# A change to a kernel

A Trainium2 kernel in raw Bass. Each change is traced through the code before it is run; then its result is given, and at the end why.

## The inputs

From the reference program:

~~~python
D_MODEL = 1024
BATCH = 1
SEQ = 1024
DEPTH = 1
DEC_BATCH = 8
DEC_SEQ = 8
PAST_LEN = 8192
PAGE_SIZE = 128
BRANCH_W = D_MODEL // 2
S5_W = BRANCH_W
S5_GROUP = 16
S5_GROUPS = S5_W // S5_GROUP
S5_STATE = 64
S5_DT_MIN = 1e-3
S5_DT_MAX = 1e-1
RWKV_W = BRANCH_W
RWKV_HEAD = 64
RWKV_HEADS = RWKV_W // RWKV_HEAD
DECAY_RANK = 64
ICLR_RANK = 64
GN_EPS = 64e-5
POOL_W = BRANCH_W
POOL_WINDOWS = (2, 4, 8, 16)
POOL_GROUPS = len(POOL_WINDOWS)
POOL_GW = POOL_W // POOL_GROUPS
POOL_BUF = max(POOL_WINDOWS) - 1
N_BRANCH = 3
RWKV_SHIFT_W = 3 * RWKV_W + DECAY_RANK + ICLR_RANK
IN_SIZES = (S5_W, S5_W, RWKV_SHIFT_W, RWKV_W, POOL_W, POOL_W, N_BRANCH * D_MODEL)
IN_W = sum(IN_SIZES)
IN_SPLITS = tuple(int(o) for o in np.cumsum(IN_SIZES)[:-1])
RWKV_SPLITS = tuple(int(o) for o in np.cumsum((RWKV_W, RWKV_W, RWKV_W, DECAY_RANK)))
NORM_EPS = 1e-6
kernel_name = "hybrid_s5_rwkv7_pool_gated_decoder_step"
~~~

The reference program's inputs, by name, type and shape:

~~~text
x_prompt: float32 [1, 1024, 1024]
x_sample: float32 [8, 8, 1024]
state_s5_re: float32 [1, 8, 32, 64]
state_s5_im: float32 [1, 8, 32, 64]
state_rwkv: float32 [1, 8, 8, 64, 64]
state_shift: float32 [1, 8, 1664]
state_pool: float32 [1, 8, 15, 512]
norm_pre: float32 [1, 1024]
norm_post: float32 [1, 1024]
w_in: float32 [1, 1024, 7296]
s5_lam_re: float32 [1, 32, 64]
s5_lam_im: float32 [1, 32, 64]
s5_log_dt: float32 [1, 32]
s5_b_re: float32 [1, 32, 64, 16]
s5_b_im: float32 [1, 32, 64, 16]
s5_c_re: float32 [1, 32, 16, 64]
s5_c_im: float32 [1, 32, 16, 64]
s5_d: float32 [1, 512]
s5_w_glu: float32 [1, 512, 512]
rwkv_mu: float32 [1, 1664]
rwkv_w0: float32 [1, 512]
rwkv_w_w2: float32 [1, 64, 512]
rwkv_a0: float32 [1, 512]
rwkv_w_a2: float32 [1, 64, 512]
rwkv_k_k: float32 [1, 512]
rwkv_k_a: float32 [1, 512]
rwkv_r_k: float32 [1, 8, 64]
rwkv_gn_w: float32 [1, 512]
rwkv_gn_b: float32 [1, 512]
pool_w: float32 [1, 4, 128, 128]
pool_scale: float32 [1, 512]
w_up_s5: float32 [1, 512, 1024]
w_up_rwkv: float32 [1, 512, 1024]
w_up_pool: float32 [1, 512, 1024]
w_o: float32 [1, 1024, 1024]
~~~

## The kernel

This version passes the check below. Parts that the changes do not touch are left out, as marked.

~~~python
from contextlib import ExitStack
import numpy as np
import concourse.bass as bass
from concourse import mybir
ALU = mybir.AluOpType
ACT = mybir.ActivationFunctionType
AX = mybir.AxisListType
F32 = mybir.dt.float32
F32R = mybir.dt.float32r
P = 128
D = 1024
KT = D // P
SEQ = 1024
NB, NS = 8, 8
# ... lines 15 to 17 left out
H, HD = 8, 64
C = 64
RB = 13
G, GC = 32, 16
# ... lines 22 to 26 left out
TILES = SEQ // P
# ... lines 28 to 31 left out
DEC = 0.6065306597126334
# ... lines 33 to 41 left out
VAT, _n = {}, 0
for _name, _k in VECS:
    VAT[_name] = (_n, _k)
    _n += _k
NVEC = _n
# ... lines 47 to 49 left out
    def after(self, ins):
        ins.then_inc(self.sem, 1)
        self.n += 1
    def wait(self, back=0):
# ... lines 54 to 75 left out
class Setup:
    def __init__(self, nc, io, e, ctx):
        sem = lambda n: ctx.enter_context(nc.semaphore(n))
        self.io, self.e = io, e
        self.rows = ctx.enter_context(nc.sbuf_tensor("vec_rows", [NVEC, P], F32))
        self.shift = ctx.enter_context(nc.sbuf_tensor("shift_rows", [NB, RB * P], F32))
        self.ps = ctx.enter_context(nc.psum_tensor("setup_ps", [P, 512], F32))
        self.ps2 = ctx.enter_context(nc.psum_tensor("setup_ps2", [P, 512], F32))
        self.loaded, self.masks, self.flipped, self.made = sem("setup_loaded"), sem("setup_masks"), sem("setup_flipped"), sem("setup_made")
    def sync(self, sp):
        io, e, rows, shift, loaded = self.io, self.e, self.rows, self.shift, self.loaded
# ... lines 87 to 89 left out
        for name, (at, k) in VAT.items():
# ... lines 91 to 96 left out
        ch = Chain(pool, masks)
        def select(out, base, pattern, mult, fill=0.0, op=ALU.is_ge):
# ... lines 99 to 109 left out
        for h0 in (0, C):
# ... lines 111 to 118 left out
        for h0 in (0, C):
# ... lines 120 to 122 left out
        for h0 in (0, C):
# ... lines 124 to 134 left out
    def tensor(self, pe):
        e, rows, shift, ps, ps2, loaded, flipped = self.e, self.rows, self.shift, self.ps, self.ps2, self.loaded, self.flipped
# ... lines 137 to 144 left out
        ch = Chain(dve, made)
# ... lines 146 to 149 left out
        at = VAT["k_a"][0]
        ch.after(dve.tensor_scalar(e.one_minus_ka[:, :], e.vec[:, at:at + 4], -1.0, 1.0, ALU.mult, ALU.add))
        ch.wait()
def phase_norm(nc, io, e):
    with ExitStack() as ctx:
        sem = lambda n: ctx.enter_context(nc.semaphore(n))
# ... lines 156 to 159 left out
        ssum, root, rstd = sb("ssum", [P, 9]), sb("root", [P, 9]), sb("rstd", [P, 9])
        ps = [ctx.enter_context(nc.psum_tensor(f"hT{i}", [P, 512], F32)) for i in range(4)]
# ... lines 162 to 247 left out
def phase_project(nc, io, e):
    blocks, R = FIRST_BLOCKS, RW
    n_it = len(blocks) // R
    with ExitStack() as ctx:
        sem = lambda n: ctx.enter_context(nc.semaphore(n))
# ... lines 253 to 255 left out
        ps = [ctx.enter_context(nc.psum_tensor(f"proj_ps{i}", [P, 512], F32)) for i in range(R)]
# ... lines 257 to 260 left out
        par, par_stored = MakeParams(nc, io, ctx, st_ps, c_ps), sem("par_stored")
# ... lines 262 to 264 left out
        with nc.Block() as block:
# ... lines 266 to 297 left out
            def _(pe):
                def body(i, first):
                    for r in range(R):
                        pe.wait_ge(lo_done, i * R + (r + 1))
                        for c, (at, n) in enumerate(CH):
                            if not (first and r == 0):
                                pe.wait_ge(ev_done, i * (3 * R) + (3 * r + c - 2))
                            for k in range(KT):
                                mm = split_mm(pe, ps[c][:, 0:n], whi[:, r, k], wlo[:, r, k], e.h_hi[:, k, at:at + n],
                                              e.h_lo[:, k, at:at + n], k == 0, k == KT - 1)
                            mm.then_inc(mm_done, 1)
# ... lines 309 to 313 left out
            def _(act):
                def split(i, r):
                    act.wait_ge(w_loaded[r], (i + 1) * 16)
                    act.activation(whi[:, r], wst[:, r], ACT.Copy).then_inc(hi_done, 1)
                def body(i, first=False, last=False):
                    for r in range(R):
                        if not first:
                            act.wait_ge(stored[r], i * 16)
                        for c, (at, n) in enumerate(CH):
                            act.wait_ge(mm_done, i * (3 * R) + (3 * r + c + 1))
                            act.activation(out[:, r, 1 + at:1 + at + n], ps[c][:, 0:n], ACT.Copy).then_inc(ev_done, 1)
                        if not last:
                            split(i + 1, r)
                act.wait_ge(zero, R)
                body(0, first=True)
                par.scalar(act)
                with act.Fori(1, n_it - 1) as i:
                    body(i)
                body(n_it - 1, last=True)
# ... lines 333 to 341 stand in the diff
    def __init__(self, e, i, prompt):
        self.i, self.prompt = i, prompt
        self.T = P if prompt else NB * NS
        self.halves = (0, 1) if prompt else (0,)
        self.turned = slice(0, P) if prompt else slice(C, P)
        self.levels = 5 if prompt else 2
        self.strict = e.up_strict if prompt else e.s_strict
        self.incl = e.up_incl if prompt else e.s_incl
        self.keep = e.keep_p if prompt else e.keep_s
        self.step = C if prompt else NS
    def fv(self, t):
        return t[:, 0:4 * self.T].rearrange("p (b t) -> p b t", b=4)
def phase_rwkv(nc, io, e):
    with ExitStack() as ctx:
        sem = lambda n: nc.alloc_semaphore(name=n)
# ... lines 357 to 363 left out
        raw, feats = sb("raw", [P, RB, P + 1]), sb("beta_kappa_rho", [P, 3, 4 * P])
        pm_all = sb("pm", [P, 2 * RB * P + 3 * P])
        pms = [pm_all[:, n * RB * P:(n + 1) * RB * P].rearrange("p (r t) -> p r t", t=P) for n in range(2)]
# ... lines 367 to 374 stand in the diff
        o0 = yk
        ab, ak, rb, rk, tm, tt_, xm = (heads3(n) for n in ("ab_t", "ak_t", "rb_t", "rk_t", "t_m", "t_t", "x_m"))
        abm_all = sb("ab_levels", [P, 5, H, C])
        abm = [abm_all[:, n] for n in range(5)]
# ... lines 379 to 385 stand in the diff
        vzm = [abm_all[:, 2 * r:2 * r + 2].rearrange("p n h k -> p (n h k)").rearrange("p (o x k) -> p o x k", o=2, x=NB) for r in range(2)]
        kCs, vz = kCt, vt
        ar = pi.rearrange("p (b x z s) -> p b x z s", b=4, x=NB, z=2)
        zo = kk.rearrange("p (z q s) -> p z q s", z=2, s=NS)
        s_new = s0_rows.rearrange("p x b k -> p (x b k)").rearrange("p (b x k) -> p b x k", b=4, x=NB)
        Q = [ctx.enter_context(nc.psum_tensor(f"q{i}", [P, 512], F32)) for i in range(6)]
        ev = {n: sem("r_" + n) for n in (
            "raw_loaded", "pm", "shift", "tanh", "lora_mm", "gates", "sq", "ssq_mm", "floor", "root", "cs", "decay", "kf", "feat",
# ... lines 394 to 398 left out
        def vb(name, T, blocks=None):
# ... lines 400 to 403 left out
        def q4(q, cols=0):
# ... lines 405 to 409 left out
        with nc.Block() as block:
            @block.sync
            def _(sp):
# ... lines 413 to 458 left out
                sp.wait_ge(ev["y_stored"], 16 * (TILES + 1))
                sp.wait_ge(ev["so_out"], 16 * 16)
            @block.gpsimd
            def _(pool):
# ... lines 463 to 467 left out
                def body(t):
                    i, T = t.i, t.T
                    fv = t.fv
                    n_lo = [0]
                    def lo_next():
# ... lines 473 to 478 stand in the diff
                    pool.tensor_tensor(fv(bonus), fv(bonus), vb("r_k", t.T), ALU.mult).then_inc(ev["bonus"], 1)
                    lo_next()
                    pool.wait_ge(ev["t_init"], i + 1)
                    for n in range(1, t.levels):
                        pool.tensor_tensor(abm[n][0:T], ab[0:T], e.lv[0:T, n:n + 1, :].to_broadcast((T, H, C)), ALU.mult).then_inc(ev["abm"], 1)
                    lo_next()
                    lo_next()
                    lo_next()
                for i in range(TILES + 1):
                    body(Tile(e, i, i < TILES))
            @block.scalar
            def _(act):
                def hi(r, count_loaded):
                    act.wait_ge(fw_loaded[r], count_loaded)
                    act.activation(whi[:, r], wst[:, r], ACT.Copy).then_inc(fw_hi, 1)
# ... lines 494 to 499 stand in the diff
                    def evacuate(stage_name):
                        while done[0] < BEFORE[stage_name] // PIECES:
                            u = done[0]
                            r, (at, n) = (u // 3) % 2, CH[u % 3]
                            if not (t.first and u < 3):
                                act.wait_ge(f_stored[u % 3], (i * 4 + u // 3) * 16)
                            act.wait_ge(f_mm, i * 12 + (u + 1))
                            act.activation(stage[:, u % 3, 0:n], fps[u % 2][:, 0:n], ACT.Copy).then_inc(f_free, 1)
# ... lines 508 to 538 stand in the diff
                        if t.prompt:
                            d, rows = (vt, bCt, kCt)[q], slice(0, P)
                        else:
                            d, rows = (vz, kCs, kCs)[q], (slice(0, T), slice(T, P), slice(0, T))[q]
                        act.activation(d[rows], Q[bank][rows, :].rearrange("p (h k) -> p h k", h=H), ACT.Copy).then_inc(ev["turned_sb"], 1)
                    evacuate("T")
                    for q in range(2):
                        act.wait_ge(ev["tm_mm"], i * 2 + (q + 1))
                        act.activation(tm[0:T, 4 * q:4 * q + 4], q4(XB[q])[0:T], ACT.Copy).then_inc(ev["tm_sb"], 1)
                    for n in range(t.levels):
                        evacuate(f"X{n}")
                        for q in range(2):
                            act.wait_ge(ev["x_mm"], level_at(t, n, q))
                            act.activation(xm[t.turned, 4 * q:4 * q + 4], q4(XB[q])[t.turned], ACT.Copy).then_inc(ev["x_sb"], 1)
                    act.wait_ge(ev["y_mm"], i + 1)
                    act.activation(yk[t.turned], Q[3][t.turned, :].rearrange("p (h k) -> p h k", h=H), ACT.Copy).then_inc(ev["y_sb"], 1)
                    if not t.prompt:
                        evacuate("Z0")
                        act.wait_ge(ev["zo_mm"], 1)
                        act.activation(zo.rearrange("p z q s -> p q z s"), Q[1][:, :].rearrange("p (q z s) -> p q z s", z=2, s=NS), ACT.Copy).then_inc(ev["zo_sb"], 1)
                    for c in t.halves:
                        evacuate(f"W{c}")
                        rows = slice(C * c, C * c + C) if t.prompt else slice(T, P)
                        act.wait_ge(ev["tw_mm"], i * 2 + (c + 1))
                        d = nz if t.prompt else vz
                        act.activation(d[rows], Q[3][rows, :].rearrange("p (h k) -> p h k", h=H), ACT.Copy, scale=-1.0).then_inc(ev["nz_sb"], 1)
                    evacuate("S1")
                    if t.prompt:
# ... lines 567 to 574 stand in the diff
                    act.activation(groot[0:T, :], gvar[0:T, :], ACT.Sqrt, scale=1.0 / HD, bias=e.eps[0:T, 1:2]).then_inc(ev["groot"], 1)
                    if not t.prompt:
# ... lines 577 to 586 stand in the diff
                ch_sem = sem("r_vec_chain")
                ch = Chain(dve, ch_sem)
                tt = dve.tensor_tensor
                def shift(t, part):
                    i, T = t.i, t.T
                    pm, cur = pms[i % 2][:, :, 0:T], raw[:, :, 1:P + 1] if t.prompt else raw[:, :, 0:T]
                    if part == 0:
                        dve.wait_ge(ev["raw_loaded"], i * 16 + 16)
                        if t.prompt:
                            tt(pm, raw[:, :, 0:P], cur, ALU.subtract).then_inc(ev["shift"], 2)
                        else:
                            c4 = cur.rearrange("p r (b s) -> p r b s", s=NS)
                            d4 = pm.rearrange("p r (b s) -> p r b s", s=NS)
                            tt(d4[:, :, :, 1:NS], c4[:, :, :, 0:NS - 1], c4[:, :, :, 1:NS], ALU.subtract).then_inc(ev["shift"], 1)
                            tt(d4[:, :, :, 0], e.shiftT, c4[:, :, :, 0], ALU.subtract).then_inc(ev["shift"], 1)
                    elif part < 3:
                        rs = (slice(0, 7), slice(7, RB))[part - 1]
                        at = VAT["mu"][0]
                        mu = v[:, at + rs.start:at + rs.stop].rearrange("p (b o) -> p b o", o=1).to_broadcast((P, rs.stop - rs.start, T))
                        if part == 1:
                            dve.wait_ge(ev["shift"], i * 4 + 2)
                        tt(pm[:, rs], pm[:, rs], mu, ALU.mult).then_inc(ev["shift"], 1)
# ... lines 609 to 636 stand in the diff
                    ch.after(tt(kk[:, 0:4 * T], kk0[:, 0:4 * T], nr[:, 0:4 * T], ALU.mult))
                    ch.wait()
                    ch.after(tt(bb[:, 0:4 * T], kk[:, 0:4 * T], av[:, 0:4 * T], ALU.mult))
                    q4s = lambda x: x[:, 0:4 * T].rearrange("p (q s) -> p q s", s=step)
                    ch.after(tt(q4s(alpha)[:, :, 1:step], q4s(kk)[:, :, 1:step], q4s(pr)[:, :, 0:step - 1], ALU.mult))
                    ch.after(dve.tensor_copy(q4s(alpha)[:, :, 0:1], q4s(kk)[:, :, 0:1]))
                    ch.wait()
                    tt(beta[:, 0:4 * T], bb[:, 0:4 * T], pi[:, 0:4 * T], ALU.mult).then_inc(ev["feat"], 1)
                    dve.wait_ge(ev["feat"], i * 3 + 1)
# ... lines 646 to 651 stand in the diff
                    else:
                        tok = lambda x: fv(x).rearrange("p b (x s) -> p b x s", s=NS)
                        ch.after(dve.tensor_copy(ar[:, :, :, 0, :], tok(alpha)))
# ... lines 655 to 657 left out
                    def prod(n, par, rows):
# ... lines 659 to 661 left out
                    rows, rs = slice(0, T), t.turned
# ... lines 663 to 668 left out
                    tt(tt_[rs], tmp[rs], e.eye2[rs, :].rearrange("p (o t) -> p o t", o=1).to_broadcast((T, H, C)), ALU.add).then_inc(ev["t_init"], 1)
                    tt(abm[0][0:T], ab[0:T], e.lv[0:T, 0:1, :].to_broadcast((T, H, C)), ALU.mult).then_inc(ev["abm0"], 1)
                    for n, (dst, m) in enumerate(((ak, t.strict), (rk, t.incl), (rb, t.incl)), 1):
                        to = rows
                        if n == 3 and not t.prompt:
                            dst, to = rk, slice(T, P)
                        dve.wait_ge(ev["prod_mm"], i * 4 + (3, 3, 4)[n - 1])
                        ch.after(tt(half(dst[to], 0), prod(n, 0, to), mb(m, to), ALU.mult))
                        tt(half(dst[to], 1), prod(n, 1, to), mb(m, to), ALU.mult).then_inc(ev["prod_sb"], 1)
# ... lines 678 to 689 left out
                    for c in t.halves:
                        dve.wait_ge(ev["y_sb"], i + 1)
                        if t.prompt:
                            rc = slice(C * (1 - c), C * (1 - c) + C)
                            dve.wait_ge(ev["z0_mm"], i * 2 + (c + 1))
# ... lines 695 to 701 left out
                            tt(new, Q[5][:, 0:4 * HD].rearrange("p (b k) -> p b k", b=4), s_d, ALU.add).then_inc(ev["s_sb"], 1)
                            if c == 0:
                                dve.wait_ge(ev["s_sb"], i * 2 + 1)
                                ch.after(tt(s_d, s_b, end_of(1), ALU.mult))
                        else:
                            dve.wait_ge(ev["zo2_mm"], 1)
                            tt(w_[rs], Q[2][rs, :].rearrange("p (h k) -> p h k", h=H), yk[rs], ALU.add).then_inc(ev["w_sb"], 1)
                            dve.tensor_copy(nz[rows], Q[4][rows, :].rearrange("p (h k) -> p h k", h=H)).then_inc(ev["o0_sb"], 2)
                    def masked(b):
                        dve.wait_ge(ev["nz_sb"], 2 * TILES + 1)
# ... lines 712 to 715 left out
                            h = 2 * b + par
                            tt(vzm[b % 2][:, par], sel, vz[:, h:h + 1, :].to_broadcast((P, NB, HD)), ALU.mult).then_inc(ev["vzm"], 1)
                    def new_state(b):
# ... lines 719 to 725 stand in the diff
                    dve.wait_ge(ev["o0_sb"], i * 2 + 2)
                    dve.wait_ge(ev["o_mm"], i + 1)
                    b8 = lambda x: x[0:T, :].rearrange("p (h o) -> p h o", o=1).to_broadcast((T, H, HD))
                    ch.after(tt(o_sb[rows], Q[2][rows, :].rearrange("p (h k) -> p h k", h=H), (o0 if t.prompt else nz)[rows], ALU.add))
                    ch.wait()
                    ch.after(dve.tensor_reduce(gsum[0:T, :], o_sb[rows], AX.X, ALU.add))
# ... lines 732 to 734 left out
                    tt(cen[rows], o_sb[rows], b8(gneg), ALU.add).then_inc(ev["cen"], 1)
                    if not t.prompt:
                        new_state(0)
# ... lines 738 to 743 stand in the diff
                        new_state(2)
                        new_state(3)
                    dve.wait_ge(ev["groot"], i + 1)
# ... lines 747 to 768 stand in the diff
                    def fill(stage_name):
                        while issued[0] < BEFORE[stage_name]:
                            u, part = divmod(issued[0], PIECES)
                            r, (at, n) = (u // 3) % 2, CH[u % 3]
                            if part == 0:
                                if u % 3 == 0:
                                    pe.wait_ge(fw_lo, i * 4 + (u // 3 + 1))
                                pe.wait_ge(f_free, i * 12 + (u + 1))
                            for k in range(2 * part, 2 * part + 2):
                                mm = split_mm(pe, fps[u % 2][:, 0:n], whi[:, r, k], wlo[:, r, k], e.h_hi[:, k, at:at + n],
                                              e.h_lo[:, k, at:at + n], k == 0, k == KT - 1)
# ... lines 780 to 816 stand in the diff
                        if src is not None:
                            pe.wait_ge(ev["feat"], i * 3 + (q + 1))
                        for b in range(4):
                            s = pms[i % 2][:, 8 + b, 0:T] if src is None else fv(src)[:, b]
                            if q == 1 and not t.prompt:
                                mm = mm_(Q[bank][T:P, b * P:(b + 1) * P], s, e.ident, **one)
                            else:
                                mm = pe.transpose(Q[bank][0:T, b * P:(b + 1) * P], s, e.ident)
                        mm.then_inc(ev["turned"], 1)
                    for n, (l, r_) in enumerate(((beta, alpha), (kappa, alpha), (kappa, rho), (beta, rho))):
# ... lines 827 to 829 left out
                        def product(to, z):
                            for b in range(4):
                                for c in t.halves:
                                    for par in (0, 1):
                                        h0 = slice(HD * par, HD * par + HD)
# ... lines 835 to 839 left out
                        product((1, 1) if n == 3 and not t.prompt else (0, 1), z).then_inc(ev["prod_mm"], 1)
# ... lines 841 to 887 left out
                    def by_state(c, co, l, s, banks):
                        for b in range(4):
                            for par in (0, 1):
                                h0 = slice(HD * par, HD * par + HD)
                                mm = mm_(Q[banks[par]][C * co:C * co + C, b * HD:(b + 1) * HD], fv(l)[h0, b, C * c:C * c + C], s[h0, b, :], **one)
                        return mm
                    def to_state(c, l, r, fresh):
                        for b in range(4):
                            for par in (0, 1):
                                h, rows = 2 * b + par, slice(C * c, C * c + C)
# ... lines 898 to 900 left out
                    if t.prompt:
                        for c in t.halves:
                            fill(f"Z{c}")
                            s = (s_a, s_b)[c]
                            if c == 0:
                                if not t.first:
                                    pe.wait_ge(ev["s_sb"], i * 2)
                                pe.wait_ge(ev["x_sb"], level_at(t, t.levels - 1, 1))
                                by_state(c, 1 - c, alpha, s, (1, 2)).then_inc(ev["z0_mm"], 1)
                                pe.wait_ge(ev["ttn"], level_at(t, t.levels - 1, 1))
                                pe.wait_ge(ev["y_sb"], i + 1)
                            else:
                                pe.wait_ge(ev["s_sb"], i * 2 + 1)
                                by_state(c, 1 - c, alpha, s, (1, 2)).then_inc(ev["z0_mm"], 1)
# ... lines 915 to 924 left out
                            pe.wait_ge(ev["nz_sb"], i * 2 + (c + 1))
                            to_state(c, bCt, nz, False).then_inc(ev["s1_mm"], 1)
                        fill("O")
                        for h in range(H):
                            for c in t.halves:
                                quad(2, c, c, h * HD, rk, vt, h, start=True, stop=False, skip_group_check=True)
                            for c in t.halves:
                                mm = quad(2, c, c, h * HD, rb, nz, h, **more)
# ... lines 933 to 938 stand in the diff
                        pe.wait_ge(ev["s0_sb"], 4)
                        pe.wait_ge(ev["x_sb"], level_at(t, t.levels - 1, 1))
                        for b in range(4):
                            for x in range(NB):
                                for par in (0, 1):
                                    h0 = slice(HD * par, HD * par + HD)
# ... lines 945 to 958 left out
                        pe.wait_ge(ev["w_sb"], 4 * TILES + 1)
# ... lines 960 to 964 left out
                        pe.wait_ge(ev["nz_sb"], 2 * TILES + 1)
# ... lines 966 to 989 left out
                        pe.wait_ge(ev["o0_sb"], 2 * TILES + 2)
                        for b in range(4):
                            turn_state(b)
                    fill("ON")
                    pe.wait_ge(ev["on"], i + 1)
                    for b in range(4):
# ... lines 996 to 1004 stand in the diff
    ES_ = BUF + NS
    with ExitStack() as ctx:
        sem = lambda n: ctx.enter_context(nc.semaphore(n))
# ... lines 1008 to 1025 left out
        ps = [ctx.enter_context(nc.psum_tensor(f"pool_ps{i}", [P, 512], F32)) for i in range(8)]
# ... lines 1027 to 1032 left out
        with nc.Block() as block:
# ... lines 1034 to 1103 left out
            def _(dve):
# ... lines 1105 to 1121 left out
                def scale(g):
# ... lines 1123 to 1129 left out
                for g, w in enumerate(WIN):
                    d, lo = w // 2, w - 1
                    dst, sdst = sums[g % 2], ssums[g % 2]
# ... lines 1133 to 1152 left out
        at = 0
# ... lines 1154 to 1168 left out
class MakeParams:
    LOADS = 17
    def __init__(self, nc, io, ctx, ps, c_ps):
        sem = lambda n: ctx.enter_context(nc.semaphore(n))
# ... lines 1173 to 1223 left out
    def vector(self, dve):
        ch = Chain(dve, self.chain)
        tt, ts = dve.tensor_tensor, dve.tensor_scalar
        dt, ldt, mag, m2, th, kf, r1, sh, si, co, ar, ai, den, u1, u2, u3, cor, coi = self.small.values()
        v, kint, tmp, L = self.v, self.kint, self.tmp, L5
        pw, wv, bt, cst, braw = v.pw, v.wv, v.bt, v.cst, self.braw
# ... lines 1230 to 1305 left out
        for dst, (x, y, o) in ((cor, (lr, li, ALU.add)), (coi, (li, lr, ALU.subtract))):
# ... lines 1307 to 1312 left out
        gb = lambda x: x.rearrange("p (g o) -> p g o", o=1).to_broadcast((P, G, GC))
# ... lines 1314 to 1319 left out
def phase_s5_tables(nc, io, e):
    L = L5
    with ExitStack() as ctx:
        sem = lambda n: ctx.enter_context(nc.semaphore(n))
# ... lines 1324 to 1328 left out
        ps = [ctx.enter_context(nc.psum_tensor(f"t5_ps{i}", [P, 512], F32)) for i in range(8)]
# ... lines 1330 to 1335 left out
        gb = lambda x, m=GC: x.rearrange("p (g o) -> p g o", o=1).to_broadcast((P, G, m))
# ... lines 1337 to 1425 left out
def phase_s5(nc, io, e):
    NG = 3
    batches = [list(range(a, min(a + NG, G))) for a in range(0, G, NG)]
    with ExitStack() as ctx:
        sem = lambda n: ctx.enter_context(nc.semaphore(n))
# ... lines 1431 to 1440 left out
        ps = [ctx.enter_context(nc.psum_tensor(f"s5_ps{i}", [P, 512], F32)) for i in range(8)]
# ... lines 1442 to 1444 left out
        with nc.Block() as block:
# ... lines 1446 to 1463 left out
            def _(pe):
                def turn(n):
# ... lines 1466 to 1575 left out
def phase_glu(nc, io, e):
    YB = 3
    with ExitStack() as ctx:
        sem = lambda n: ctx.enter_context(nc.semaphore(n))
# ... lines 1580 to 1585 left out
        ps = [ctx.enter_context(nc.psum_tensor(f"glu_ps{i}", [P, 512], F32)) for i in range(8)]
# ... lines 1587 to 1692 left out
def phase_up(nc, io, e):
    w_up = [io[n] for n in UP_WEIGHTS]
    NB3 = 3
    with ExitStack() as ctx:
        sem = lambda n: ctx.enter_context(nc.semaphore(n))
# ... lines 1698 to 1703 left out
        ps = [ctx.enter_context(nc.psum_tensor(f"up_ps{i}", [P, 512], F32)) for i in range(6)]
# ... lines 1705 to 1707 left out
        with nc.Block() as block:
# ... lines 1709 to 1724 left out
            def _(act):
                def body(i, first):
                    for u in range(UN):
                        if not (first and u < 2):
                            act.wait_ge(w_loaded[u % 2], i * (16 * 3) + 16 * (u // 2 + 1))
                            act.wait_ge(mm_done, i * (3 * UN) + 3 * (u - 1))
                            act.activation(whi[:, u % 2], wst[:, u % 2], ACT.Copy).then_inc(w_hi, 1)
                        act.wait_ge(g_loaded[u % 2], i * (16 * 3) + 16 * (u // 2 + 1))
                        act.activation(gate[:, u % 2], gate[:, u % 2], ACT.Sigmoid).then_inc(sig, 1)
                        if u in (0, 3) and not (first and u == 0):
                            merged_hi(i, u)
# ... lines 1736 to 1743 left out
            def _(pool):
# ... lines 1745 to 1747 left out
                def body(i, first):
                    for u in range(UN):
                        if not (first and u < 2):
                            pool.wait_ge(w_hi, i * UN + (u + 1))
                            pool.tensor_tensor(wlo[:, u % 2], wst[:, u % 2], whi[:, u % 2].bitcast(F32), ALU.subtract).then_inc(w_lo, 1)
                        if u in (0, 3) and not (first and u == 0):
                            merged_lo(i, u)
# ... lines 1755 to 1760 left out
            def _(pe):
                def body(i, first):
                    for u in range(UN):
                        br = u % 3
                        pe.wait_ge(w_lo, i * UN + (u + 1))
                        for c, (at, n) in enumerate(CH):
                            q = 3 * u + c
                            if not (first and q < 6):
                                pe.wait_ge(gated, i * (3 * UN) + (q - 5))
                            for k in range(WB):
                                mm = split_mm(pe, ps[q % 6][:, 0:n], whi[:, u % 2, k], wlo[:, u % 2, k], yh[:, br, k, at:at + n],
                                              yl[:, br, k, at:at + n], k == 0, k == WB - 1)
                            mm.then_inc(mm_done, 1)
# ... lines 1774 to 1777 left out
            def _(dve):
                def body(i, first):
                    for u in range(UN):
                        dve.wait_ge(sig, i * UN + (u + 1))
                        if u in (0, 3) and not (first and u == 0):
                            dve.wait_ge(m_lo, i * 2 + u // 3)
                        for c, (at, n) in enumerate(CH):
                            q = 3 * u + c
                            dve.wait_ge(mm_done, i * (3 * UN) + (q + 1))
                            dst = acc[:, at:at + n] if u % 3 == 0 else gu[:, q % 2, 0:n]
                            dve.tensor_tensor(dst, ps[q % 6][:, 0:n], gate[:, u % 2, at:at + n], ALU.mult).then_inc(gated, 1)
                            dve.wait_ge(gated, i * (3 * UN) + (q + 1))
                            if u % 3 == 0:
                                dve.sem_inc(summed, 1)
                            else:
                                dve.tensor_tensor(acc[:, at:at + n], acc[:, at:at + n], dst, ALU.add).then_inc(summed, 1)
                                dve.wait_ge(summed, i * (3 * UN) + (q + 1))
# ... lines 1795 to 1797 left out
def phase_out(nc, io, e):
    with ExitStack() as ctx:
        sem = lambda n: ctx.enter_context(nc.semaphore(n))
# ... lines 1801 to 1806 left out
        ss, s1, root, rstd = sb("o_ss", [P, 2, 9]), sb("o_s1", [P, 9]), sb("o_root", [P, 9]), sb("o_rstd", [P, 9])
        ps = [ctx.enter_context(nc.psum_tensor(f"out_ps{i}", [P, 512], F32)) for i in range(8)]
# ... lines 1809 to 1811 left out
        g_loaded, w_hi, w_lo, mm_done, sq, s1_done, root_done, rs, normed, summed = [sem("o_" + n) for n in (
            "g_loaded", "w_hi", "w_lo", "mm", "sq", "s1_done", "root_done", "rs", "normed", "summed")]
        tiles = [(t * P, P if t < TILES else NB * NS) for t in range(TILES + 1)]
        with nc.Block() as block:
            @block.sync
            def _(sp):
                def rows(name, t, n):
# ... lines 1819 to 1902 left out
        e.ident = sb("ident", [P, P])[:, :]
# ... lines 1904 to 1908 left out
            e.ones_bd = sb("ones_bd", [P, P])[:, :]
# ... lines 1910 to 1921 left out
            e.lora_w = sb("lora_w", [P, W])
# ... lines 1923 to 2031 left out
~~~

## The check

Each version is built for the chip and then run in the instruction-level simulator with its race detector on. The run must end, and the outputs must be finite and agree with the reference within bounds. A version can fail by a data race, a semaphore race, a deadlock, NaN or inf, wrong values, a read of memory that it has not written, or a refusal by the build. The simulator fills memory that was never written with NaN and refuses most reads of bytes that still belong to an earlier tile.

## Change 1, to the kernel above

~~~diff
--- before.py
+++ after.py
@@ -333,9 +333,9 @@
 FILL_BLOCKS = ([B_S5Z + b for b in range(4)] + [B_RWZ + b for b in range(4)] + [B_PLZ + b for b in range(4)]
                + [B_GATE + b for b in range(24)])
 PIECES = 4
-BEFORE = {"lora": 3, "ssq": 6, "turn": 12, "A": 14, "T": 16, "X0": 18, "XT0": 19, "X1": 20, "XT1": 21, "X2": 22, "XT2": 23,
-          "X3": 24, "XT3": 25, "X4": 26, "XT4": 27, "Z0": 28, "W0": 30, "S0": 31, "Z1": 32, "W1": 34, "S1": 35, "O": 36,
-          "ON": 41, "end": 48}
+BEFORE = {"turn": 5, "A": 7, "T": 9, "X0": 11, "XT0": 13, "X1": 15, "XT1": 16, "X2": 18, "XT2": 19, "X3": 21, "XT3": 22,
+          "X4": 24, "XT4": 25, "Z0": 26, "W0": 28, "S0": 29, "Z1": 31, "W1": 33, "S1": 34, "O": 36, "lora": 37, "ssq": 40,
+          "ON": 42, "end": 48}
 PROD = [((1, 2), 0), ((3, 5), 0), ((3, 5), 1), ((4, 0), 0)]
 XB, TXB, XTB = (1, 2), (3, 5), (4, 0)
 class Tile:
@@ -367,8 +367,8 @@
         fm = lambda n: sb(n, [P, 4 * P])[:, :]
         tw = sb("tw", [64, P])
         sg, av, cs, pr, pi, kk0, sq, nr, kk, kf, bonus, y_tile = (fm(n) for n in (
-            "sg_on", "a_bC", "cs_yv", "decay_prod", "decay_inv", "kk0_b", "sq_alpha_bonus", "norm_kC", "kk", "kf_gsq", "rk_bonus", "y_tile"))
-        bb, bC, kC, alpha, bt, yv = kk0, av, nr, sq, sq, cs
+            "sg", "a_bC", "cs", "decay_prod", "decay_inv", "kk0_b", "sq_alpha", "norm_kC", "kk", "kf_gsq", "rk_bonus", "y_tile"))
+        bb, bC, kC, alpha, bt = kk0, av, nr, sq, bonus
         beta, kappa, rho = (feats[:, n] for n in range(3))
         heads3 = lambda n: sb(n, [P, H, HD])[:, :, :]
         vt, bCt, kCt, yk, w_, nz, o_sb = (heads3(n) for n in ("v_t", "bC_t", "kC_t", "ak_v_o", "w_z", "neg_z", "o_sum"))
@@ -379,7 +379,7 @@
         s_a, s_b, s_d = e.s_a[:, :, :], sb("s_b", [P, 4, HD])[:, :, :], sb("s_decayed", [P, 4, HD])[:, :, :]
         gsum, gneg, gvar, groot, grs = (sb(n, [P, H]) for n in ("gsum", "gneg", "gvar", "groot", "grs"))
         tmp, cen = w_, o_sb
-        gsq, on = (x.rearrange("p (h k) -> p h k", h=H) for x in (kf, sg))
+        gsq, on = kf.rearrange("p (h k) -> p h k", h=H), xm
         s0_rows = sb("s0_rows", [P, NB, 4, HD])[:, :, :, :]
         s0t = pm_all[:, RB * P:RB * P + NB * 4 * HD].rearrange("p (x b k) -> p x b k", x=NB, k=HD)
         s_out = s0t.rearrange("p x b k -> p (x b k)").rearrange("p (b j r) -> p b j r", b=4, j=4)
@@ -473,6 +473,8 @@
                         if t.prompt or n_lo[0] < 2:
                             lo(n_lo[0] % 2, i * 4 + (3 + n_lo[0]))
                         n_lo[0] += 1
+                    if i:
+                        pool.wait_ge(ev["y_out"], i)
                     pool.wait_ge(ev["kf"], i + 1)
                     pool.tensor_tensor(fv(bonus), pm_of(t, 0), fv(kf), ALU.mult).then_inc(ev["bonus"], 1)
                     pool.wait_ge(ev["bonus"], i * 2 + 1)
@@ -494,6 +496,30 @@
                 hi(0, 16)
                 hi(1, 16)
                 act.sem_inc(f_free, 2)
+                def gates(t):
+                    i, fv, T = t.i, t.fv, t.T
+                    act.wait_ge(ev["pm"], i + 1)
+                    if i:
+                        act.wait_ge(ev["lora_mm"], i)
+                    act.activation(tw[:, 0:T], pms[i % 2][0:64, 12, 0:T], ACT.Tanh).then_inc(ev["tanh"], 1)
+                    act.wait_ge(ev["lora_mm"], i + 1)
+                    for b in range(4):
+                        for q, (dst, name) in enumerate(((sg, "w0"), (av, "a0"))):
+                            at = VAT[name][0] + b
+                            act.activation(fv(dst)[:, b], Q[(0, 3)[q]][:, b * T:(b + 1) * T], ACT.Sigmoid,
+                                           bias=v[:, at:at + 1]).then_inc(ev["gates"], 1)
+                def sample_state():
+                    act.wait_ge(ev["y_out"], TILES)
+                    for r, bank in enumerate((0, 3, 4, 5)):
+                        act.wait_ge(ev["s0_mm"], r + 1)
+                        act.activation(s0t[:, 2 * r:2 * r + 2].rearrange("p x b k -> p (x b k)"), Q[bank][:, :], ACT.Copy).then_inc(ev["s0_sb"], 1)
+                def decays(t):
+                    i, T = t.i, t.T
+                    act.wait_ge(ev["cs"], i + 1)
+                    act.activation(pr[:, 0:4 * T], cs[:, 0:4 * T], ACT.Exp, scale=-DEC).then_inc(ev["decay"], 1)
+                    act.activation(pi[:, 0:4 * T], cs[:, 0:4 * T], ACT.Exp, scale=DEC).then_inc(ev["decay"], 1)
+                    act.wait_ge(ev["floor"], i + 1)
+                    act.activation(nr[:, 0:4 * T], nr[:, 0:4 * T], ACT.Sqrt).then_inc(ev["root"], 1)
                 def body(t):
                     i, fv, T = t.i, t.fv, t.T
                     done = [0]
@@ -508,31 +534,6 @@
                             if u % 3 == 2 and (t.prompt or u < 6):
                                 hi(r, (i * 2 + (u // 6 + 2)) * 16)
                             done[0] += 1
-                    def bend(t):
-                        act.wait_ge(ev["pm"], t.i + 1)
-                        if t.i:
-                            act.wait_ge(ev["lora_mm"], t.i)
-                        act.activation(tw[:, 0:t.T], pms[t.i % 2][0:64, 12, 0:t.T], ACT.Tanh).then_inc(ev["tanh"], 1)
-                    if t.first:
-                        bend(t)
-                    if not t.prompt:
-                        act.wait_ge(ev["y_out"], TILES)
-                        for r, bank in enumerate((0, 3, 4, 5)):
-                            act.wait_ge(ev["s0_mm"], r + 1)
-                            act.activation(s0t[:, 2 * r:2 * r + 2].rearrange("p x b k -> p (x b k)"), Q[bank][:, :], ACT.Copy).then_inc(ev["s0_sb"], 1)
-                    evacuate("lora")
-                    act.wait_ge(ev["lora_mm"], i + 1)
-                    for b in range(4):
-                        for q, (dst, name) in enumerate(((sg, "w0"), (av, "a0"))):
-                            at = VAT[name][0] + b
-                            act.activation(fv(dst)[:, b], Q[(0, 3)[q]][:, b * T:(b + 1) * T], ACT.Sigmoid,
-                                           bias=v[:, at:at + 1]).then_inc(ev["gates"], 1)
-                    act.wait_ge(ev["cs"], i + 1)
-                    act.activation(pr[:, 0:4 * T], cs[:, 0:4 * T], ACT.Exp, scale=-DEC).then_inc(ev["decay"], 1)
-                    act.activation(pi[:, 0:4 * T], cs[:, 0:4 * T], ACT.Exp, scale=DEC).then_inc(ev["decay"], 1)
-                    evacuate("ssq")
-                    act.wait_ge(ev["floor"], i + 1)
-                    act.activation(nr[:, 0:4 * T], nr[:, 0:4 * T], ACT.Sqrt).then_inc(ev["root"], 1)
                     evacuate("turn")
                     for q, bank in enumerate((4, 5, 0)):
                         act.wait_ge(ev["turned"], i * 3 + (q + 1))
@@ -567,8 +568,9 @@
                         act.wait_ge(ev["o0_mm"], i + 1)
                         for par, bank in enumerate((4, 0)):
                             act.activation(half(o0, par), q4(bank), ACT.Copy).then_inc(ev["o0_sb"], 1)
-                        bend(Tile(e, i + 1, i + 1 < TILES))
                     evacuate("O")
+                    if t.prompt:
+                        gates(Tile(e, i + 1, i + 1 < TILES))
                     act.wait_ge(ev["cen"], i + 1)
                     act.activation(gsq[0:T], cen[0:T], ACT.Square).then_inc(ev["gsq"], 1)
                     act.wait_ge(ev["gvar"], i + 1)
@@ -577,10 +579,17 @@
                         for b in range(4):
                             act.wait_ge(ev["so_mm"], b + 1)
                             act.activation(s_out[:, b].rearrange("p j r -> p (j r)"), Q[(4, 3)[b % 2]][:, :], ACT.Copy).then_inc(ev["so_sb"], 1)
+                    evacuate("ssq")
+                    if t.prompt:
+                        decays(Tile(e, i + 1, i + 1 < TILES))
                     evacuate("end")
+                gates(Tile(e, 0, True))
+                decays(Tile(e, 0, True))
                 for i in range(TILES + 1):
                     t = Tile(e, i, i < TILES)
                     t.first = i == 0
+                    if not t.prompt:
+                        sample_state()
                     body(t)
             @block.vector
             def _(dve):
@@ -609,28 +618,33 @@
                     else:
                         dve.wait_ge(ev["shift"], i * 4 + 4)
                         tt(pm, pm, cur, ALU.add).then_inc(ev["pm"], 1)
-                def body(t):
-                    i, fv, T, step = t.i, t.fv, t.T, t.step
-                    if t.first:
-                        for part in range(4):
-                            shift(t, part)
+                def keys(t):
+                    i, fv, T = t.i, t.fv, t.T
                     dve.wait_ge(ev["pm"], i + 1)
+                    if i:
+                        dve.wait_ge(ev["z0_mm"], 2 * i)
                     ch.after(tt(fv(kk0), pm_of(t, 1), vb("k_k", T), ALU.mult))
                     ch.wait()
                     tt(sq[:, 0:4 * T], kk0[:, 0:4 * T], kk0[:, 0:4 * T], ALU.mult).then_inc(ev["sq"], 1)
+                def decay_sums(t):
+                    i, T = t.i, t.T
                     dve.wait_ge(ev["gates"], i * 8 + 8)
                     dve.tensor_tensor_scan(cs[:, 0:4 * T], t.keep, sg[:, 0:4 * T], 0.0, ALU.mult, ALU.add).then_inc(ev["cs"], 1)
+                def mixed_keys(t):
+                    i, fv, T = t.i, t.fv, t.T
                     for b in range(4):
                         at = VAT["k_a"][0] + b
                         ch.after(dve.tensor_scalar(fv(kf)[:, b], fv(av)[:, b], v[:, at:at + 1], e.one_minus_ka[:, b:b + 1], ALU.mult, ALU.add))
                     ch.wait()
                     tt(fv(kf), fv(kf), pm_of(t, 1), ALU.mult).then_inc(ev["kf"], 1)
                     dve.wait_ge(ev["ssq_mm"], i + 1)
-                    dve.tensor_scalar(nr[:, 0:4 * T], Q[2][:, 0:4 * T], 1e-24, None, ALU.max).then_inc(ev["floor"], 1)
+                    dve.tensor_scalar(nr[:, 0:4 * T], Q[5][:, 0:4 * T], 1e-24, None, ALU.max).then_inc(ev["floor"], 1)
                     dve.wait_ge(ev["decay"], i * 2 + 2)
                     dve.wait_ge(ev["kf"], i + 1)
                     ch.after(tt(kappa[:, 0:4 * T], kf[:, 0:4 * T], pi[:, 0:4 * T], ALU.mult))
                     ch.after(tt(fv(rho), pm_of(t, 0), fv(pr), ALU.mult))
+                def features(t):
+                    i, fv, T, step = t.i, t.fv, t.T, t.step
                     dve.wait_ge(ev["root"], i + 1)
                     ch.after(dve.reciprocal(nr[:, 0:4 * T], nr[:, 0:4 * T]))
                     ch.wait()
@@ -646,6 +660,8 @@
                     pend = q4s(pr)[:, :, step - 1:step].to_broadcast((P, 4 * T // step, step))
                     tt(q4s(bC), q4s(beta), pend, ALU.mult).then_inc(ev["feat"], 1)
                     tt(q4s(kC), q4s(kappa), pend, ALU.mult).then_inc(ev["feat"], 1)
+                def body(t):
+                    i, fv, T = t.i, t.fv, t.T
                     end_of = lambda c: fv(pr)[:, :, C * c + C - 1:C * c + C].to_broadcast((P, 4, HD))
                     if t.prompt:
                         ch.after(tt(s_d, s_a, end_of(0), ALU.mult))
@@ -719,7 +735,9 @@
                         dve.wait_ge(ev["up_mm"], b + 1)
                         x = s_new[:, b]
                         tt(x, x, Q[(1, 5)[b % 2]][:, :].rearrange("p (x k) -> p x k", x=NB), ALU.add).then_inc(ev["s_new"], 1)
-                    if not t.prompt:
+                    if t.prompt:
+                        keys(after)
+                    else:
                         dve.wait_ge(ev["s0d"], 1)
                         masked(0)
                         masked(1)
@@ -738,6 +756,8 @@
                         masked(2)
                         new_state(1)
                         masked(3)
+                    if t.prompt:
+                        decay_sums(after)
                     dve.wait_ge(ev["gsq"], i + 1)
                     dve.tensor_reduce(gvar[0:T, :], gsq[0:T], AX.X, ALU.add).then_inc(ev["gvar"], 1)
                     if not t.prompt:
@@ -747,22 +767,65 @@
                     ch.after(dve.reciprocal(grs[0:T, :], groot[0:T, :]))
                     ch.wait()
                     tt(on[0:T], cen[0:T], b8(grs), ALU.mult).then_inc(ev["on"], 1)
+                    if t.prompt:
+                        mixed_keys(after)
                     if not t.first:
                         dve.wait_ge(ev["y_stored"], i * 16)
                     dve.wait_ge(ev["on_mm"], i + 1)
                     ch.after(tt(fv(bt), Q[0 if not t.prompt else 1][:, 0:4 * T].rearrange("p (b t) -> p b t", b=4), pm_of(t, 2), ALU.mult))
                     for b in range(4):
                         gw, gb = VAT["gn_w"][0] + b, VAT["gn_b"][0] + b
-                        ch.after(dve.tensor_scalar(fv(yv)[:, b], Q[2][:, b * T:(b + 1) * T], v[:, gw:gw + 1], v[:, gb:gb + 1], ALU.mult, ALU.add))
+                        ch.after(dve.tensor_scalar(fv(y_tile)[:, b], Q[2][:, b * T:(b + 1) * T], v[:, gw:gw + 1], v[:, gb:gb + 1], ALU.mult, ALU.add))
                     ch.wait()
-                    tt(y_tile[:, 0:4 * T], yv[:, 0:4 * T], bt[:, 0:4 * T], ALU.add).then_inc(ev["y_out"], 1)
+                    tt(y_tile[:, 0:4 * T], y_tile[:, 0:4 * T], bt[:, 0:4 * T], ALU.add).then_inc(ev["y_out"], 1)
                     dve.wait_ge(ev["y_out"], i + 1)
+                    if t.prompt:
+                        features(after)
+                first = Tile(e, 0, True)
+                for part in range(4):
+                    shift(first, part)
+                keys(first)
+                decay_sums(first)
+                mixed_keys(first)
+                features(first)
                 for i in range(TILES + 1):
                     t = Tile(e, i, i < TILES)
                     t.first = i == 0
                     body(t)
             @block.tensor
             def _(pe):
+                mm_ = pe.matmul
+                one = dict(start=True, stop=True)
+                def sample_state():
+                    pe.wait_ge(ev["s0_loaded"], 16)
+                    pe.wait_ge(ev["s_sb"], 2 * TILES)
+                    pe.wait_ge(ev["o0_sb"], 2 * TILES)
+                    pe.wait_ge(ev["gates"], 8 * TILES + 8)
+                    pe.wait_ge(ev["floor"], TILES + 1)
+                    rows = s0_rows.rearrange("p x b k -> p (x b) k")
+                    for r, bank in enumerate((0, 3, 4, 5)):
+                        for q in range(8):
+                            for par in (0, 1):
+                                h0 = slice(HD * par, HD * par + HD)
+                                mm = mm_(Q[bank][h0, q * HD:(q + 1) * HD], rows[h0, 8 * r + q, :], e.ident[h0, h0], **one)
+                        mm.then_inc(ev["s0_mm"], 1)
+                def lora(t):
+                    i, T = t.i, t.T
+                    pe.wait_ge(ev["tanh"], i + 1)
+                    pe.wait_ge(ev["pm"], i + 1)
+                    if i:
+                        pe.wait_ge(ev["o0_sb"], 2 * i)
+                        pe.wait_ge(ev["nz_sb"], 2 * i)
+                    for b in range(4):
+                        mm_(Q[0][:, b * T:(b + 1) * T], e.lora_w[0:64, b * P:(b + 1) * P], tw[:, 0:T], **one)
+                        mm = mm_(Q[3][:, b * T:(b + 1) * T], e.lora_w[64:128, b * P:(b + 1) * P], pms[i % 2][64:128, 12, 0:T], **one)
+                    mm.then_inc(ev["lora_mm"], 1)
+                def norms(t):
+                    i, T = t.i, t.T
+                    pe.wait_ge(ev["sq"], i + 1)
+                    if i:
+                        pe.wait_ge(ev["s_sb"], 2 * i)
+                    mm_(Q[5][:, 0:4 * T], e.ones_bd, sq[:, 0:4 * T], **one).then_inc(ev["ssq_mm"], 1)
                 def body(t):
                     i, fv, T = t.i, t.fv, t.T
                     issued = [0]
@@ -780,37 +843,12 @@
                             if part == PIECES - 1:
                                 mm.then_inc(f_mm, 1)
                             issued[0] += 1
-                    mm_ = pe.matmul
                     def quad(bank, rc, oc, col, l, r, h, n=HD, **kw):
                         return mm_(Q[bank][C * oc:C * oc + C, col:col + n], l[C * rc:C * rc + C, h, :], r[C * rc:C * rc + C, h, :], **kw)
-                    one = dict(start=True, stop=True)
                     more = dict(start=False, stop=True, skip_group_check=True)
-                    if not t.prompt:
-                        pe.wait_ge(ev["s0_loaded"], 16)
-                        pe.wait_ge(ev["s_sb"], 2 * TILES)
-                        pe.wait_ge(ev["o0_sb"], 2 * TILES)
-                        rows = s0_rows.rearrange("p x b k -> p (x b) k")
-                        for r, bank in enumerate((0, 3, 4, 5)):
-                            for q in range(8):
-                                for par in (0, 1):
-                                    h0 = slice(HD * par, HD * par + HD)
-                                    mm = mm_(Q[bank][h0, q * HD:(q + 1) * HD], rows[h0, 8 * r + q, :], e.ident[h0, h0], **one)
-                            mm.then_inc(ev["s0_mm"], 1)
-                    fill("lora")
-                    pe.wait_ge(ev["tanh"], i + 1)
-                    pe.wait_ge(ev["pm"], i + 1)
+                    fill("turn")
                     if not t.prompt:
                         pe.wait_ge(ev["s0_sb"], 4)
-                    elif i:
-                        pe.wait_ge(ev["o0_sb"], 2 * i)
-                    for b in range(4):
-                        mm_(Q[0][:, b * T:(b + 1) * T], e.lora_w[0:64, b * P:(b + 1) * P], tw[:, 0:T], **one)
-                        mm = mm_(Q[3][:, b * T:(b + 1) * T], e.lora_w[64:128, b * P:(b + 1) * P], pms[i % 2][64:128, 12, 0:T], **one)
-                    mm.then_inc(ev["lora_mm"], 1)
-                    fill("ssq")
-                    pe.wait_ge(ev["sq"], i + 1)
-                    mm_(Q[2][:, 0:4 * T], e.ones_bd, sq[:, 0:4 * T], **one).then_inc(ev["ssq_mm"], 1)
-                    fill("turn")
                     for q, (bank, src) in enumerate(((4, None), (5, bC), (0, kC))):
                         if q == 1:
                             fill("A")
@@ -933,6 +971,11 @@
                         mm.then_inc(ev["o_mm"], 1)
                         pe.wait_ge(ev["bonus"], i * 2 + 2)
                         mm_(Q[1][:, 0:4 * T], e.ones_bd, bonus[:, 0:4 * T], **one)
+                        after = Tile(e, i + 1, i + 1 < TILES)
+                        fill("lora")
+                        lora(after)
+                        fill("ssq")
+                        norms(after)
                     else:
                         fill("Z0")
                         pe.wait_ge(ev["ar_sb"], 1)
@@ -996,9 +1039,13 @@
                         mm = pe.transpose(Q[2][:, b * T:(b + 1) * T], on[0:T, 2 * b:2 * b + 2, :].rearrange("p h k -> p (h k)"), e.ident[0:T, 0:T])
                     mm.then_inc(ev["on_mm"], 1)
                     fill("end")
+                lora(Tile(e, 0, True))
+                norms(Tile(e, 0, True))
                 for i in range(TILES + 1):
                     t = Tile(e, i, i < TILES)
                     t.first = i == 0
+                    if not t.prompt:
+                        sample_state()
                     body(t)
 def phase_pool(nc, io, e):
     EX = BUF + SEQ
~~~

### Trace

1. The hunks in order.
 - `BEFORE` is renumbered; "lora" and "ssq" move behind "O".
 - Aliases: `bt` becomes `bonus`, `yv` becomes `y_tile`, `on` becomes `xm`; `sg` and `cs` are no longer shared.
 - Pool gains a wait on `y_out`.
 - Scalar gets `gates`, `sample_state` and `decays`, with the next tile's parts called inside the body.
 - Vector splits its head into `keys`, `decay_sums`, `mixed_keys`, `features`; the norm sum is read from `Q[5]` instead of `Q[2]`.
 - Vector calls those four for the next tile: `keys` ahead of `cen`, the other three between `cen` and the body's end.
 - Tensor gets `sample_state`, `lora` (Q0, Q3) and `norms` (Q5). The next tile's calls follow the bonus matmul, and tile 0's precede the loop.

2. Piece counts, prompt tile. Initially `f_free` is 2, so unit u needs u-1 evacuations.
 - Evacuated by stage: turn 1, T 2, X0 2, X1 3, X2 4, X3 5, X4 6, W0 7, W1 8, O 9, ssq 10, end 12.
 - Tensor reaches unit 2 at T (needs 1), unit 3 at XT0 (2), unit 4 at X2 (3), unit 5 at X3 (4), unit 6 at XT4 (5), unit 7 at S0 (6).
 - Unit 8 comes at W1 (7), unit 9 at lora (8), unit 10 at ON (9), unit 11 at end (10).
 - Each need is met by an earlier scalar stage. The matching `f_mm` counts (12 pieces by XT0 for X1, 28 by W0, 36 by O, 40 by ssq) are filled in time.

3. Could pool's first `lo_next()` block `abm`? Unit 2 was evacuated at "turn" (12//4=3) and now at "X1" (15//4=3). Its `hi` releases pool, and the `abm` products follow. Scalar reaches X1 after level 0's `x_sb`, and level 0's mask `abm[0]` comes from Vector. A cycle would need the level-0 matmul to wait for a pool product. Those tensor lines are left out, and nothing printed asks for it.

4. Sample tile counts: X1 gives 3, Z0 6, W0 7. Formerly "Z0" filled 28 pieces, enough for W0's 7 units; now it fills 26. Scalar's `evacuate("W0")` therefore needs two more pieces before `tw_mm`. The fills between Z0 and `nz_sb` are left out, so a missing `fill("W0")` cannot be excluded or shown. Filling Z0 to 26 itself needs 5 evacuations, where X1 supplies 3; scalar's `evacuate("Z0")` supplies the rest once `y_mm` has come. For prompt tiles `y_mm` precedes `fill("Z0")`, since the printed Z0 code waits `y_sb`; for the sample it sits in left-out lines.

5. Does the crossed head of the next tile cycle? For i=0: scalar after `o0_sb` and O runs `gates(1)`. It waits `pm` 2 and `lora_mm` 1, increments `tanh` to 2, then waits `lora_mm` 2. Tensor issues `o_mm`, waits `bonus` 2, then `lora(1)` waits `tanh` 2, `pm` 2, `o0_sb` 2, `nz_sb` 2. None of those needs `cen`. Vector: `keys(1)` gives `sq` 2, then `cen`, `decay_sums(1)` waits `gates` 16, then `gvar` waits `gsq`, which scalar issues after `gates(1)`. Tensor `norms(1)` needs `sq` 2 and `s_sb` 2. Vector passes `groot`, writes `on`, and `mixed_keys(1)` waits `ssq_mm` 2 and `decay` 4. Scalar reaches decay after `evacuate("ssq")`, with 40 pieces already filled ahead of `norms`. Then `floor` 2 releases the root and `features(1)` waits it. No cycle. At i=7 the same holds with T=64.

6. Is `pm` of the next tile issued before `keys(after)`? The old scalar waited it before `gsq`, and Vector waited `gsq` for `gvar`. All prompt lines between `cen` and that wait are printed and contain no shift. The shift therefore stands before `cen`.

7. PSUM.
 - Q0 and Q3 for `lora(1)`: scalar's last reads are counted by `o0_sb` 2 and `nz_sb` 2.
 - Q5: `s_sb` 2 covers the state add.
 - Q2 and Q1 are still read by Vector in the output step. The next writers of Q1 and Q2 are products, after `feat` of the next tile; `features` stands behind `y_out`.
 - The q=0 transpose writes Q4 with no `feat`, and its reader was counted by `o0_sb`.
 - Sample: `gates` 72 closes Q0 and Q3, `floor` 9 closes Q5, `o0_sb` 16 closes Q4. The Trainium skill's PSUM page states that two engines in one bank and quadrant collide whatever the columns, so each bank needs such a wait; each has one.

8. SBUF reuse.
 - `sq`/`alpha`: `keys(after)` waits `z0_mm` 2(i+1), behind both state reads and the earlier products.
 - `features` overwrites `sq` after `ssq_mm`.
 - `av`/`bC` and `nr`/`kC` were consumed by `turned`, already waited by scalar, whose later results Vector waited.
 - `rho` is rewritten in `mixed_keys` after `o_mm` and `o0_sb`.
 - `pr` of tile i is last read by the chained `s_d` product, before `cs` of the next tile.
 - `kf`: `gvar` has finished, since `groot` was waited.

9. `on` in `xm`: tensor's level reads precede `o_mm`, which Vector waited. Scalar's next `xm` write waits `x_mm` of the next tile, behind the transposes; the Trainium skill says matmuls complete in program order. The shape is [P, H, HD], as the old view had. Sample writes rows 0:64, while scalar's own sample rows are 64:128.

10. `bt` in `bonus`: the bonus matmul precedes `on_mm`, waited before the write. Pool's next write waits `y_out` i, past the add that reads `bt`. `y_tile` is first written after `y_stored`, and `ch.wait()` closes the chain before the in-place add.

11. Sample state: `s0t` lies over `pms[1]`, tile 7's data; scalar waits `y_out` 8. Tile 8 uses `pms[0]`. `s0_rows` was read by `s0_mm` before `pr` of tile 8 existed; now `pr` comes first. The decay multiply behind `s0d` is in left-out Vector lines. If it stands past a `prod_mm` wait it is ordered, and no printed line places it earlier. In `body`, `after` on Vector is defined in left-out lines, since shifts of the next tile already ran there.

12. Tile 0: scalar `gates(0)`, tensor `lora(0)` and Vector `keys(0)` use counts of 1 with `if i` skipping the rest; all first reads have writers. No buffer is added, so space does not grow.

13. Weighing: no printed fault is found. The riskiest new access is `norms(after)` writing Q5 during the old tile, closed by `pe.wait_ge(ev["s_sb"], 2 * i)`. The remaining doubt is the sample fill counts and the `s0d` placement in unseen lines, which would show as a deadlock or a race. A pass is expected.

Verdict before the run: it passes the check (chance of passing: 75 in 100).

### Result

The version passed the check. It also gave the right result on a Trainium2 chip.

## Why change 1 passed

A near version failed with a data race:

~~~text
PsumBankConflict: PSUM bank conflict (core 0): PE WRITE(q4) and the earlier Activation READ(q4) both use PSUM bank 6, partitions 0-31, and nothing orders them: the earlier instruction is Activation instruction #539 and engine PE is only synchronized with Activation instructions through #535.
Prior Instruction I-2995 : ACT Activation wait:S[r_s0_mm]>=3 out=[dt.float32@pm_set+2688:[[3712, 128], [1, 512]]] in=[dt.float32@q4_set:[[512, 128], [1, 512]], 0, 1, 0] func=ActivationFunctionType.Copy  update:S[r_s0_sb]++1
[cut]
~~~

From that version to this one:

~~~diff
--- before.py
+++ after.py
@@ -848,4 +848,6 @@
                     more = dict(start=False, stop=True, skip_group_check=True)
                     fill("turn")
+                    if not t.prompt:
+                        pe.wait_ge(ev["s0_sb"], 4)
                     for q, (bank, src) in enumerate(((4, None), (5, bC), (0, kC))):
                         if q == 1:
~~~

The place that could most easily have broken is the sample tile's entry. Scalar's `sample_state` copies Q0, Q3, Q4 and Q5 into `s0t`, each copy incrementing `s0_sb`. Tensor's first compute writes afterwards in `body` are the q=0 transposes into `Q[4]`, with `src` None and so no `feat` wait. `fill("turn")` touches only `fps`.

In the kernel before change 1, the `s0_sb` 4 wait stood before the lora matmuls and covered these transposes too. Change 1 moves lora out of `body` but keeps `pe.wait_ge(ev["s0_sb"], 4)` after `fill("turn")`.

The near version lacks those two lines. Its message names a PE write of q4 against Activation #539, the copy that waits `r_s0_mm` >= 3 and updates `r_s0_sb`: the third copy, r=2, bank `Q[4]`. PE was synchronized with Activation only through #535. The PE instruction is not printed; it is likely a q=0 transpose. The waits in tensor's `sample_state` (`gates`, `floor`, `o0_sb`) precede these copies and cannot order them.

The deciding rule comes from the message and agrees with the PSUM page of the Trainium skill: two engines on one bank and quadrant must be ordered. The data hazard alone, overwriting unread state, needs that wait too. Later reuse of Q5 and Q0 without it was not run.

The trace in hindsight. The forecast was right. Steps 5 and 7 decided it, by showing that the crossed head has no cycle and that tensor's early bank writes are ordered. The result settles step 4's doubt over the sample fills and step 11's over `s0d`; both rested on left-out lines, as did step 3's level-0 products.

Step 7 is false for the sample tile where it says of the q=0 write to Q4 that "its reader was counted by `o0_sb`". There the last reader is scalar's third `s0t` copy, counted by `s0_sb`, and the wait for 4 in `body` orders it. `o0_sb` 16 only admits the earlier `s0_mm` write. The trace never quoted the line whose absence failed in the near version.

To carry over. When a change moves a block of matmuls that carried a semaphore wait, list every PSUM bank that wait covered and check that the first later write to each, a transpose without its own wait included, still stands behind it.
